# A change to a kernel

A Trainium2 kernel in raw Bass. Each change is traced through the code before it is run; then its result is given, and at the end why.

## The inputs

From the reference program:

~~~python
D_MODEL = 1024
BATCH = 1
SEQ = 256
DEPTH = 1
N_META = 16
HEAD_DIM = 64
ATTN_HEADS = (D_MODEL // 2) // HEAD_DIM
KV_HEADS = 2
GQA_GROUP = ATTN_HEADS // KV_HEADS
ATTN_WIDTH = ATTN_HEADS * HEAD_DIM
KV_WIDTH = KV_HEADS * HEAD_DIM
LRU_WIDTH = D_MODEL // 2
LRU_BLOCKS = 8
LRU_BLOCK = LRU_WIDTH // LRU_BLOCKS
LRU_C = 8.0
CONV_WIDTH = 4
WINDOW = 128
BLOCK = 128
PAD = BLOCK - N_META
MIX_WIDTH = ATTN_WIDTH + LRU_WIDTH
IN_WIDTH = ATTN_WIDTH + 2 * KV_WIDTH + 2 * LRU_WIDTH
D_FF = 4 * D_MODEL
EPS = 1e-6
NEG = -1e30
HEAD_DIM_2 = 128
N_HEADS_MOBA = 8
N_HEADS_GDN = 8
MOBA_WIDTH = N_HEADS_MOBA * HEAD_DIM_2
GDN_WIDTH = N_HEADS_GDN * HEAD_DIM_2
MOBA_BLOCK = 256
MOBA_TOPK = 3
MOBA_Q_CHUNK = 32
GDN_CHUNK = 64
ROPE_THETA = 10000.0
D_FF_2 = -(-8 * D_MODEL // (3 * 256)) * 256
PLE_DIM = 256
IN_SIZES = (MOBA_WIDTH, MOBA_WIDTH, MOBA_WIDTH, 3 * GDN_WIDTH, GDN_WIDTH,
            N_HEADS_GDN, N_HEADS_GDN, D_MODEL, D_MODEL)
IN_WIDTH_2 = int(sum(IN_SIZES))
def setup_inputs(seed=0):
    out = dict(first_inputs(seed))
    for name, value in second_inputs(seed + 1).items():
        if name != "x":
            out[name + "_2"] = value
    return out
def setup_inputs(seed=0):
    import zlib
    import numpy as np
    out = dict(_drawn_inputs(seed))
    spreads = {}
    factors = {'b_a': 30.738, 'b_x': 8.0, 'attn_sinks': 8.0}
    for name, (base, spread) in spreads.items():
        noise = np.random.default_rng([zlib.crc32(name.encode()), seed]).standard_normal(out[name].shape)
        drawn = base * np.exp(spread * noise) if base else spread * noise
        out[name] = __import__('jax').numpy.asarray(drawn.astype(out[name].dtype))
    for name, factor in factors.items():
        out[name] = (out[name] * factor).astype(out[name].dtype)
    return out
~~~

## The kernel

This version passes the check below. Parts that the changes do not touch are left out, as marked.

~~~python
from contextlib import ExitStack
import numpy as np
import concourse.bass as bass
from concourse import mybir
F32 = mybir.dt.float32
F32R = mybir.dt.float32r
ALU = mybir.AluOpType
ACT = mybir.ActivationFunctionType
AX = mybir.AxisListType.X
P = 128
D = 1024
KC = D // P
S = 256
# ... lines 14 to 24 left out
PAIRS = HEADS2 // 2
# ... lines 26 to 85 left out
    n, before = [0, 0], []
# ... lines 87 to 99 left out
EMPTIED = bank_counts()
AFTER = [[EMPTIED[min(n + 1, 2 * P_ALL - 1)][b] for n in range(2 * P_ALL)] for b in range(2)]
EMPTIED0 = [e[0] for e in EMPTIED] + [0] * 64
EMPTIED1 = [e[1] for e in EMPTIED] + [0] * 64
def along(table, at, stride, i):
    if isinstance(i, int):
        return table[at + stride * i]
    step = table[at + stride] - table[at]
    assert table[at + 2 * stride] - table[at + stride] == step
    return i * step + table[at]
# ... lines 110 to 138 left out
def build(nc, A):
    ctx = ExitStack()
    with ctx:
# ... lines 142 to 145 left out
        ps = ctx.enter_context(nc.psum_tensor("ps", [P, 8, 512], F32))
        acc, fm, ma, mb = ps[:, 0:4, :], ps[:, 4:6, :], ps[:, 6, :], ps[:, 7, :]
# ... lines 148 to 154 left out
        yTh = sb("yTh", [P, KC, S], F32R)
        yTl = sb("yTl", [P, KC, S], F32R)
# ... lines 157 to 164 left out
        R = sb("R", [P, REGION])
# ... lines 166 to 206 left out
        ga = carve(c2, KC, S)
# ... lines 208 to 216 left out
        sc = carve(c2, 6, 2, 2)
# ... lines 218 to 220 left out
        cvn = carve(c2, 6, S)
        c3 = [c2[0]]
        qk = carve(c3, 4, S)
        qr = carve(c3, 4, S)
        rot = carve(c3, 4, S)
# ... lines 226 to 230 left out
        cv = carve(c4, 6, S)
        c5 = [0]
        rk = carve(c5, 4 * S)
        sq = rk
        kbe = carve(c5, 2, P)
        kdec = carve(c5, 2, P)
        vb = carve(c5, 4, P)
# ... lines 238 to 259 left out
        gb_s = gain[:, :, :].rearrange("p a (m n) -> p (a m) n", n=S)
# ... lines 261 to 265 left out
        ident = cst[:, C_IDENT:C_TRI]
# ... lines 267 to 269 left out
        emptied = [sem("fm0_emptied"), sem("fm1_emptied")]
# ... lines 271 to 279 left out
        act_chain, dve_chain = sem("act_chain"), sem("dve_chain")
# ... lines 281 to 301 left out
        rot_out, rope_out, s2_ps, s2_max, s2_exp, s2_p, p2T_ps, p2T_a, p2T_v, o2_ps, o2_hi, o2_lo = (
            sem(n) for n in ("rope_halves", "rope_ready", "moba_scores", "moba_max", "moba_exp", "moba_p", "moba_pT",
                             "moba_pT0_ready", "moba_pT1_ready", "moba_o", "moba_o_hi", "moba_o_lo"))
        cv_out, silu_qk, silu_v, sq_out, ssq_ps, rk_out, qkn_out, gb_out, gcb_ps, t12_out, dt_out, dl_out = (
            sem(n) for n in ("gdn_conv", "gdn_silu_qk", "gdn_silu_v", "gdn_squares", "gdn_square_sums", "gdn_inv_norms", "gdn_qk_ready",
                             "gdn_g_rows", "gdn_gc_rows", "gdn_exponents", "gdn_decay_up", "gdn_decay_low"))
        vT_ps, kT_ps, kk_ps, kq_ps, attn_out, qeg_out, kv_out, A_out, inv_start, x0_out, xt0_ps, xt0_out = (
            sem(n) for n in ("gdn_v_rows", "gdn_k_rows", "gdn_kk_products", "gdn_kq_products", "gdn_attn_ready", "gdn_q_scaled", "gdn_kv_scaled", "gdn_A_ready", "inv_identity_ready",
                             "inv_x0_ready", "inv_xt0_in_psum", "inv_xt0_ready"))
        lv_p, lv_pm, lv_z, lv_x, lv_xt = ([sem(f"{n}{g}") for g in range(2)] for n in (
            "inv_p_in_psum", "inv_p_ready", "inv_z_in_psum", "inv_x_ready", "inv_xt_ready"))
        vb_out, sz_out, os_out = sem("gdn_vb_ready"), sem("gdn_gate_ready"), sem("gdn_o_copied")
# ... lines 314 to 316 left out
        tok_out = sem("token_rows_copied")
        sig_a, sig_b, mg_out, mg_hi, mg_lo = (sem(n) for n in ("gate_a_sig", "gate_b_sig", "merged", "merged_hi", "merged_lo"))
# ... lines 319 to 332 left out
        def _(sp):
# ... lines 334 to 340 left out
            def load(p, src, stride=0, i=0):
# ... lines 342 to 345 left out
                else:
                    sp.wait_ge(w_lo, along([2 * q + 2 for q in REUSE], p, stride, i))
# ... lines 348 to 409 left out
        def _(pool):
# ... lines 411 to 438 left out
                pool.dma_start(ab_w, A["w_in_2"][0][:, IN2_B:IN2_B + 16].rearrange("(k p) n -> p k n", p=P)).then_inc(small2, 16)
            pool.dma_start(dt_row[:, 0, :], A["dt_bias_2"][0].partition_broadcast(P)).then_inc(small2, 16)
            pool.dma_start(dt_row[:, 1, :], A["a_log_2"][0].partition_broadcast(P)).then_inc(small2, 16)
            pool.dma_start(gnorm, A["gdn_norm_2"][0].partition_broadcast(P)).then_inc(small2, 16)
            pool.memset(raw[:, :, 0:3], 0.0).then_inc(filled, 1)
            pool.wait_ge(mg_lo, 2)
            pool.dma_start(p_in, A["p_2"][0, 0].rearrange("(t p) n -> p t n", p=P)).then_inc(p_loaded, 16)
            for n in range(5, 9):
                gain_free(n)
                pool.dma_start(gain[:, n % 2, :], A[GAINS[n]][0].partition_broadcast(P)).then_inc(gain_loaded[n % 2], 16)
        @block.scalar
        def _(act):
            ch = Chain(act, act_chain)
            def hi(pu, stride=0, i=0):
# ... lines 453 to 456 left out
                if not isinstance(i, int):
                    assert stride % (2 * UNITS) == 0 or stride == 12
                    assert PLAN[(pu + stride) // 2] == PLAN[p]
                if isinstance(i, int):
                    pu, i, stride = pu + stride * i, 0, 0
                    p, layout = pu // 2, PLAN[pu // 2][0]
                if j == 0:
                    act.wait_ge(w_loaded[SLOT[p]], along(LOADS, p, stride // 2, i))
                if pu >= UNITS or not isinstance(i, int):
# ... lines 466 to 469 left out
            def root(src, at):
                n = src.shape[0]
                ch.link(act.activation(junk[0:n, :], src, ACT.Square, accum_out=st[0:n, at:at + 1]))
                act.activation(st[0:n, at + 4:at + 5], st[0:n, at:at + 1], ACT.Sqrt, bias=eps[0:n, 0:1], scale=1.0 / D).then_inc(stat, 1)
            pieces = [1]
            def root_of(at):
                act.activation(nst[:, at + 3:at + 4], nst[:, at + 1:at + 2], ACT.Sqrt, bias=nst[:, at + 2:at + 3], scale=1.0 / D).then_inc(stat, 1)
            def square_half(src, half, at):
                cols_ = slice(half * 512, half * 512 + 512)
                ch.link(act.activation(junk[:, cols_], src, ACT.Square, accum_out=nst[:, at + half:at + half + 1]))
                if half == 0:
                    ch.mark(act.activation(nst[:, at + 2:at + 3], nst[:, at:at + 1], ACT.Identity, bias=eps[:, 0:1], scale=1.0 / D))
# ... lines 482 to 501 left out
            act.dma_start(ident, A["cst"][:, C_IDENT:C_TRI]).then_inc(ident_loaded, 16)
# ... lines 503 to 514 left out
            act.activation(xTh[:, :, 0:META], ma[:, 0:KC * META].rearrange("p (k n) -> p k n", k=KC), ACT.Copy).then_inc(ut_hi, 1)
# ... lines 516 to 523 left out
            ins.then_inc(emptied[0], 1)
# ... lines 525 to 527 left out
            act.activation(v1[0:META, 2, :], ma[0:META, 256:384], ACT.Copy).then_inc(v1_out, 1)
# ... lines 529 to 531 left out
            act.activation(lam_t[:, 1, :], lam_t[:, 0, :], ACT.Exp, scale=-1.0).then_inc(lam_e, 1)
            act.wait_ge(filled, 4)
            for m in range(4):
                unit_wait(2 + m)
                act.activation(qT1[:, m, :], fm[:, m % 2, 0:S], ACT.Copy).then_inc(emptied[m % 2], 1)
# ... lines 537 to 547 left out
            def oT_hi(b):
                act.wait_ge(o1T_ps, b + 1)
                act.activation(yTh[:, 0:4, b * P:(b + 1) * P], ma[:, :].rearrange("p (k n) -> p k n", k=4), ACT.Copy).then_inc(o1T_hi, 1)
            act.wait_ge(filled, 4)
            for m in range(LT):
                unit_wait(6 + m)
                act.activation(xr_pad[:, m, 3:3 + T1], fm[:, m % 2, 0:T1], ACT.Copy).then_inc(emptied[m % 2], 1)
# ... lines 555 to 557 left out
            for m in range(2):
                unit_wait(10 + m)
                act.activation(gy[:, m, :], fm[:, m % 2, 0:S], ACT.Copy).then_inc(emptied[m % 2], 1)
                hi(14 + m)
            act.preload_act_table(ACT.Sigmoid)
            for m in range(LT):
                act.wait_ge(r_ps, m + 1)
                act.activation(r_g[:, m, :], fm[:, m % 2, 0:T1], ACT.Sigmoid, bias=cwb[:, m, 5:6]).then_inc(emptied[m % 2], 1)
                act.activation(i_g[:, m, :], (ma, mb)[m % 2][:, 0:T1], ACT.Sigmoid, bias=cwb[:, m, 6:7]).then_inc(i_act, 1)
            pT_copy(0)
            act.wait_ge(sp_ready, 1)
            for b in range(2):
                act.wait_ge(emptied[b], EMPTIED[GATE_UNIT][b])
            for m in range(LT):
                act.activation(th_[:, m, :], r_g[:, m, :], ACT.Tanh, scale=lam_t[:, 6, m:m + 1]).then_inc(tanh_out, 1)
            for m in range(LT):
                act.activation(a_[:, m, :], r_g[:, m, :], ACT.Exp, scale=lam_t[:, 7, m:m + 1]).then_inc(a_out, 1)
            act.wait_ge(a_out, LT)
            act.activation(a2, a_, ACT.Square).then_inc(a_out, 1)
            for m in range(2):
                unit_wait(12 + m)
                act.activation(gy[:, 2 + m, :], fm[:, m % 2, 0:S], ACT.Copy).then_inc(emptied[m % 2], 1)
# ... lines 580 to 584 left out
            for b in range(2):
                act.wait_ge(emptied[b], EMPTIED[14][b])
            act.activation(gy, gy, ACT.Gelu_apprx_tanh).then_inc(gelu_out, 1)
            act.wait_ge(rec_out, 1)
            act.activation(yTh[:, 4:8, :], gy, ACT.Copy).then_inc(rec_hi, 1)
# ... lines 590 to 607 left out
            def ffn1_hidden(fu, par, n0, stride=0, i=0):
                for j in range(2):
                    unit_wait(fu + j, stride, i)
                    act.activation(hid_t[:, j, :], fm[:, j, 0:S], ACT.Relu).then_inc(emptied[j], 1)
# ... lines 612 to 635 left out
            hi(F + 67)
            act.wait_ge(small2, 16 * 8)
            act.activation(ab_h, ab_w, ACT.Copy).then_inc(ab_hi, 1)
# ... lines 639 to 655 stand in the diff
                    for t in range(NT):
                        ins = act.activation(va[:, t, :], acc[:, t, 0:S], ACT.Copy)
                    ins.then_inc(tok_out, 1)
                hi(fu + 4, stride, a)
            def gdn_unit(c, fu, stride, a, pair):
                unit_wait(fu, stride, a)
                first = isinstance(pair, int) and pair == 0
                later = not first
                if c < 6:
                    if later:
                        act.wait_ge(cv_out, (pair - 1) * 3 + (c // 2 + 1))
                    act.activation(raw[:, c, 3:3 + S], fm[:, c % 2, 0:S], ACT.Copy).then_inc(emptied[c % 2], 1)
                elif c == 7:
                    if later:
                        act.wait_ge(sz_out, pair)
                    for t in range(NT):
                        ins = act.activation(zr[:, t, :], acc[:, t, 0:S] if first else ps[:, 6 + t, 0:S], ACT.Copy)
                    ins.then_inc(tok_out, 1)
                hi(fu + 4, stride, a)
            def gateb_unit(c, fu, stride, a, pair):
                unit_wait(fu, stride, a)
                act.activation(gb_s[:, c, :], fm[:, c % 2, 0:S], ACT.Copy).then_inc(emptied[c % 2], 1)
                hi(fu + 4, stride, a)
            def moba_stage(s, a):
# ... lines 680 to 683 left out
                            ins = act.activation(p2[:, j, lo_:hi_], sm2[:, j, lo_:hi_], ACT.Exp,
                                                 bias=st[:, 16 + 2 * n + j:17 + 2 * n + j], accum_out=st[:, 8 + 2 * n + j:9 + 2 * n + j])
                    ins.then_inc(s2_exp, 1)
# ... lines 687 to 709 stand in the diff
                        act.wait_ge(ssq_ps, a * 2 + (n + 1))
# ... lines 711 to 722 stand in the diff
                        act.activation(kdec[:, j, :], acc[:, 0, j * P:(j + 1) * P], ACT.Copy, scale=sc[:, 4, 0, j:j + 1])
                        ins = act.activation(kbe[:, j, :], acc[:, 0, (2 + j) * P:(3 + j) * P], ACT.Copy, scale=sc[:, 3, 1, j:j + 1])
                    ins.then_inc(kv_out, 1)
# ... lines 726 to 731 stand in the diff
                if s == 18:
                    act.wait_ge(so_ps, a + 1)
                    act.activation(S1, acc[:, 1, 0:256].rearrange("p (j n) -> p j n", j=2), ACT.Copy).then_inc(S1_out, 1)
                if s == 19:
                    act.wait_ge(vn_ps, a + 1)
# ... lines 737 to 742 stand in the diff
                    decays(a + 1)
                if s == 15:
                    act.wait_ge(tok_out, a + (PAIRS + 1))
                    if not (isinstance(a, int) and a == 0):
                        act.wait_ge(y_out, a)
                    act.activation(sz, zr, ACT.Silu).then_inc(sz_out, 1)
                if s == 20:
                    act.wait_ge(o_ps, a + 1)
                    act.activation(o_s, acc[:, 2, :].rearrange("p (r n) -> p r n", r=4), ACT.Copy).then_inc(os_out, 1)
                    if not (isinstance(a, int) and a == PAIRS - 1):
                        start_inverse()
            def decays(b):
                act.wait_ge(t12_out, b + 1)
                act.activation(eg, mb[:, 256:512].rearrange("p (j n) -> p j n", j=2), ACT.Exp)
                for pr in range(4):
                    c, j = pr // 2, pr % 2
                    act.activation(dt_[:, pr, :], dt_[:, pr, :], ACT.Exp, bias=sc[:, 2, c, j:j + 1])
                    ins = act.activation(dl_[:, pr, :], dl_[:, pr, :], ACT.Exp, bias=sc[:, 1, c, j:j + 1])
                ins.then_inc(dt_out, 1)
            def out_root(b):
                act.wait_ge(os_out, b + 1)
                for pr in range(4):
                    ins = act.activation(junk[:, 512 + pr * P:640 + pr * P], o_s[:, pr, :], ACT.Square, accum_out=st[:, pr:pr + 1])
                ch.link(ins)
                ch.link(act.activation(st[:, 4:8], st[:, 0:4], ACT.Ln, bias=eps[:, 0:1], scale=1.0 / P))
                act.activation(st[:, 4:8], st[:, 4:8], ACT.Exp, scale=-0.5).then_inc(og_out, 1)
            def out_hi(b):
                act.wait_ge(yT_ps, b + 1)
                dst = ybh[:, bass.ds(b * 2, 2), :].rearrange("p j (c n) -> p j c n", c=2)
                act.activation(dst, ma[:, :].rearrange("p (c j n) -> p j c n", c=2, j=2), ACT.Copy).then_inc(yb_hi, 1)
            def pair_round(weave, stage, unit, fu, a, pair, mine=0):
                before = ch.n
                for s, done in enumerate(finished(weave)):
                    stage(s, a)
                    for c in done:
                        unit(c, fu + c, 8, a, pair)
                return ch.n - before if isinstance(ch.n, int) else None
            M, G = 2 * P_MOBA, 2 * P_GDN
            for c in range(8):
                moba_unit(c, M + c, 8, 0, 0)
                if c == 1:
                    act.wait_ge(ab_out, 1)
                    act.activation(g_all[:, 0, :, :], ma[:, 256:288].rearrange("p (t n) -> p t n", t=2)[:, :, 0:8], ACT.Sigmoid).then_inc(ab_act, 1)
                    ch.link(act.activation(tmp16[:, 1, :], tmp16[:, 0, :], ACT.Abs))
                    act.activation(tmp16[:, 2, :], tmp16[:, 1, :], ACT.Exp, scale=-1.0).then_inc(ab_act, 1)
# ... lines 788 to 790 left out
            act.activation(g_all[:, 2, :, :], gcs[:, 0], ACT.Copy, scale=-1.0)
# ... lines 792 to 797 left out
            start_inverse()
            pair_round(GDN_WEAVE, gdn_stage, gdn_unit, G + 8, 0, 1)
            for i in rounds(act, 2, ch, 4):
# ... lines 801 to 817 stand in the diff
            act.activation(pT_h.rearrange("p k (t n) -> p t k n", t=2), ma[:, :].rearrange("p (t k n) -> p t k n", t=2, k=2),
                           ACT.Copy).then_inc(pT_hi, 1)
            def ple_rows(t):
                unit_wait(2 * P_PLE + 1)
                act.activation(e_row[:, t, :], high[:, 2 * t:2 * t + 2, :].rearrange("p b n -> p (b n)"), ACT.Copy).then_inc(emptied[t], 1)
# ... lines 823 to 838 left out
            def silu_gate(fu, stride=0, i=0, k=0):
                for j in range(2):
# ... lines 841 to 843 left out
                    act.activation(gate_s[:, j, :], fm[:, j, 0:S], ACT.Silu).then_inc(swi_a, 1)
# ... lines 845 to 851 left out
            for t in range(NT):
                ch.link(act.activation(junk[:, :], e_row[:, t, :], ACT.Square, accum_out=st[:, 16 + t:17 + t]))
# ... lines 854 to 863 left out
            act.activation(st[:, 20:22], st[:, 16:18], ACT.Sqrt, bias=eps[:, 0:1], scale=1.0 / D).then_inc(e_root, 1)
# ... lines 865 to 876 left out
            for n in range(2 * NT):
# ... lines 878 to 881 left out
                act.activation(u[:, n // 2, n % 2 * 512:n % 2 * 512 + 512], acc[:, n, :], ACT.Sigmoid).then_inc(fin_sig, 1)
        @block.vector
        def _(dve):
# ... lines 885 to 887 left out
            def lo(pu, stride=0, i=0):
# ... lines 889 to 896 left out
                TT(split_view(wl, pu % UNITS, layout), raw_unit(SLOT[p], j, layout),
                   split_view(wh, pu % UNITS, layout).bitcast(F32), ALU.subtract).then_inc(w_lo, 1)
# ... lines 899 to 913 left out
            def piece_lo(n, off=0):
# ... lines 915 to 917 left out
                TT(xTl[:, ks, off + t * P:off + (t + 1) * P], acc[:, n, :].rearrange("p (k n) -> p k n", n=P),
                   xTh[:, ks, off + t * P:off + (t + 1) * P].bitcast(F32), ALU.subtract).then_inc(ut_lo, 1)
# ... lines 920 to 950 left out
            TT(xTl[:, :, 0:META], ma[:, 0:KC * META].rearrange("p (k n) -> p k n", k=KC), xTh[:, :, 0:META].bitcast(F32),
               ALU.subtract).then_inc(ut_lo, 1)
# ... lines 953 to 996 left out
            def oT_lo(b):
                dve.wait_ge(o1T_hi, b + 1)
                TT(yTl[:, 0:4, b * P:(b + 1) * P], ma[:, :].rearrange("p (k n) -> p k n", k=4),
                   yTh[:, 0:4, b * P:(b + 1) * P].bitcast(F32), ALU.subtract).then_inc(o1T_lo, 1)
            def convolve(q):
                for b in range(2):
                    dve.wait_ge(emptied[b], AFTER[b][7 + 2 * q])
# ... lines 1004 to 1040 left out
            TT(yTl[:, 4:8, :], gy, yTh[:, 4:8, :].bitcast(F32), ALU.subtract).then_inc(rec_lo, 1)
# ... lines 1042 to 1059 left out
            def ffn1_hidden(fu, par, n0, stride=0, i=0):
                for j in range(2):
                    lo(fu + j + 4, stride, i)
                    dve.wait_ge(emptied[j], along(AFTER[j], fu + j, stride, i))
# ... lines 1064 to 1066 left out
                for j in range(2):
                    k = i * (stride // 2) + 2 * n0 + j + 1
                    dve.wait_ge(hid_hi, k)
                    TT(hid_l[:, par, j, :], hid_q[:, j, :], hid_h[:, par, j, :].bitcast(F32), ALU.subtract).then_inc(hid_lo, 1)
# ... lines 1071 to 1092 left out
            TT(ab_l, ab_w, ab_h.bitcast(F32), ALU.subtract).then_inc(ab_lo, 1)
            def pair_unit(c, fu, stride, a, pair):
                lo(fu + 4, stride, a)
            def rope(b):
                cosb = cst[:, C_COS:C_SIN].unsqueeze(1).to_broadcast([P, 4, S])
                sinb = cst[:, C_SIN:C_END].unsqueeze(1).to_broadcast([P, 4, S])
                dve.wait_ge(rot_out, b + 1)
                TT(qr, qk, cosb, ALU.mult)
                link(TT(rot, rot, sinb, ALU.mult))
                TT(qr, qr, rot, ALU.add).then_inc(rope_out, 1)
            def moba_stage(s, a):
# ... lines 1104 to 1129 left out
                if s == 4:
                    dve.wait_ge(o2_hi, a + 1)
                    TT(yTl[:, bass.ds(a * 2, 2), :], ma[:, :].rearrange("p (j n) -> p j n", j=2),
                       yTh[:, bass.ds(a * 2, 2), :].bitcast(F32), ALU.subtract).then_inc(o2_lo, 1)
# ... lines 1134 to 1138 left out
            def conv_pair(q, fu, stride, a, b):
                for n in range(2):
                    dve.wait_ge(emptied[n], along(AFTER[n], fu + 2 * q + 1, stride, a))
                if not (isinstance(b, int) and b == 0):
                    dve.wait_ge(silu_v if q == 2 else silu_qk, b)
                for m in (2 * q, 2 * q + 1):
                    ins = TS(cvn[:, m, :], raw[:, m, 0:S], cw[:, 0, m:m + 1], None, ALU.mult)
                for tap in range(1, 4):
                    link(ins)
                    for m in (2 * q, 2 * q + 1):
                        ins = STT(cvn[:, m, :], raw[:, m, tap:tap + S], cw[:, tap, m:m + 1], cvn[:, m, :], ALU.mult, ALU.add)
                ins.then_inc(cv_out, 1)
# ... lines 1151 to 1156 left out
            def grow(x, n, odd, z):
                v = half_blocks(x, n, odd)
                return TT(v, v, z, ALU.subtract)
            def gdn_stage(s, a):
                if s == 1:
                    for n, q in enumerate((1, 0)):
                        dve.wait_ge(rk_out, a * 2 + (n + 1))
                        x = cv[:, 2 * q:2 * q + 2, :].rearrange("p a b -> p (a b)")
                        TT(x, x, rk[:, q * 512:(q + 1) * 512], ALU.mult).then_inc(qkn_out, 1)
                final = isinstance(a, int) and a == PAIRS - 1
                if s == 3:
                    dve.wait_ge(kk_ps, a + 1)
                    dve.wait_ge(dt_out, a + 1)
                    for pr in range(4):
                        ins = STT(A_[:, pr, :], acc[:, 1, pr * P:(pr + 1) * P], sc[:, 0, pr // 2, pr % 2:pr % 2 + 1], dl_[:, pr, :], ALU.mult, ALU.mult)
# ... lines 1172 to 1178 left out
                if s == 4:
                    dve.wait_ge(kq_ps, a + 1)
                    STT(attnT, rows4(acc[:, 2, :]), SC2, dt_, ALU.mult, ALU.mult).then_inc(attn_out, 1)
                    STT(qeg, cv[:, 0:2, P:2 * P], SC2, eg, ALU.mult, ALU.mult).then_inc(qeg_out, 1)
                if s == 8 and not (isinstance(a, int) and a == PAIRS - 1):
                    dve.wait_ge(kv_out, a + 1)
                    dve.wait_ge(qeg_out, a + 1)
                    prepare(a + 1)
                if s == 10 and not (isinstance(a, int) and a == PAIRS - 1):
                    exponents(a + 1)
                if 5 <= s < 17 and s % 2 == 1:
                    lv = (s - 5) // 2 + 1
                    for g in range(2):
# ... lines 1192 to 1213 left out
                if s == 11 and not (isinstance(a, int) and a == 0):
                    out_rows(a - 1)
                if s == 14 and not (isinstance(a, int) and a == 0):
                    out_lo(a - 1)
            def prepare(b):
                link(dve.tensor_copy(sc, g_all[:, 0:6, :, bass.ds(b * 2, 2)]))
                gsrc = sc[:, 5, :, :].rearrange("p c j -> p (c j)").unsqueeze(2).to_broadcast([P, 4, P])
                dve.tensor_copy(gb, gsrc).then_inc(gb_out, 1)
            def exponents(b):
                dve.wait_ge(gcb_ps, b + 1)
                TT(dt_, rows4(mb[:, :]), spread(cst[:, C_MUP:C_MLOW]), ALU.add)
                TT(dl_, spread(cst[:, C_MLOW:C_LEV]), rows4(mb[:, :]), ALU.subtract).then_inc(t12_out, 1)
            def out_rows(b):
                dve.wait_ge(og_out, b + 1)
                dve.wait_ge(sz_out, b + 1)
                for pr in range(4):
                    ins = STT(y_[:, pr, :], o_s[:, pr, :], st[:, 4 + pr:5 + pr], gnorm, ALU.mult, ALU.mult)
                link(ins)
                TT(y_, y_, sz.rearrange("p t (j n) -> p (t j) n", j=2), ALU.mult).then_inc(y_out, 1)
            def out_lo(b):
# ... lines 1234 to 1236 left out
                TT(dst, ma[:, :].rearrange("p (c j n) -> p j c n", c=2, j=2), hi_, ALU.subtract).then_inc(yb_lo, 1)
            def pair_round(weave, stage, unit, fu, a, pair):
                late = []
                for s, done in enumerate(finished(weave)):
# ... lines 1241 to 1244 left out
                    for c in late:
                        unit(c, fu + c, 8, a, pair)
                    late = []
            M, G = 2 * P_MOBA, 2 * P_GDN
            for c in range(8):
                pair_unit(c, M + c, 8, 0, 0)
                if c == 1:
                    dve.wait_ge(abT_ps, 1)
                    x_dt = tmp16[:, 0, :].rearrange("p (t n) -> p t n", t=2)
                    TT(x_dt, ma[:, 256:288].rearrange("p (t n) -> p t n", t=2)[:, :, 8:16],
# ... lines 1255 to 1265 left out
            TT(g_all[:, 6, :, :], gcs[:, 1], g_all[:, 1, :, :], ALU.subtract).then_inc(gc_ready, 1)
# ... lines 1267 to 1276 left out
            dve.wait_ge(sig_a, 1)
            for m in range(KC):
                pu = 2 * P_PROJA + m
                dve.wait_ge(unit_done, pu + 1)
                TT(ga[:, m, :], ga[:, m, :], fm[:, m % 2, 0:S], ALU.mult).then_inc(emptied[m % 2], 1)
# ... lines 1282 to 1287 stand in the diff
            for m in range(KC):
                pu = 2 * P_PROJB + m
                dve.wait_ge(unit_done, pu + 1)
                ins = TT(gb_s[:, m, :], gb_s[:, m, :], fm[:, m % 2, 0:S], ALU.mult)
                ins.then_inc(emptied[m % 2], 1)
# ... lines 1293 to 1301 stand in the diff
            TT(pT_l.rearrange("p k (t n) -> p t k n", t=2), ma[:, :].rearrange("p (t k n) -> p t k n", t=2, k=2),
               pT_h.rearrange("p k (t n) -> p t k n", t=2).bitcast(F32), ALU.subtract).then_inc(pT_lo, 1)
            add_rows(5, 0)
# ... lines 1305 to 1316 left out
            def hid2_mul(fu, stride=0, i=0, k=0):
                for j in range(2):
# ... lines 1319 to 1323 left out
                    TT(hid2[:, j, :], gate_s[:, j, :], (ma, mb)[j][:, 0:S], ALU.mult).then_inc(swi_m, 1)
                    lo(fu + j + 4, stride, i)
                for j in range(2):
                    n = i * (stride // 3) + 2 * k + j + 1
                    dve.wait_ge(swi_hi, n)
                    TT(hid2_l[:, j, :], hid2[:, j, :], hid2_h[:, j, :].bitcast(F32), ALU.subtract).then_inc(swi_lo, 1)
# ... lines 1330 to 1360 left out
        def _(pe):
# ... lines 1362 to 1364 left out
            def bank_ready(j, pu, stride=0, i=0):
                n = along((EMPTIED0, EMPTIED1)[j], pu, stride, i)
                if not isinstance(n, int) or n > 0:
                    pe.wait_ge(emptied[j], n)
# ... lines 1369 to 1492 left out
            for b in range(2):
                pe.wait_ge(emptied[b], EMPTIED[6][b])
# ... lines 1495 to 1500 left out
            for m in range(LT):
                pe.wait_ge(xc_ready, m // 2 + 1)
                pe.wait_ge(emptied[m % 2], EMPTIED[GATE_UNIT][m % 2] - LT // 2 + m // 2)
# ... lines 1504 to 1508 left out
                mm((ma, mb)[m % 2][:, 0:T1], wx_bd[:, m, :], xc[:, m, :], start=True, stop=True).then_inc(r_ps, 1)
# ... lines 1510 to 1515 left out
            for b in range(2):
                pe.wait_ge(emptied[b], EMPTIED[14][b])
# ... lines 1518 to 1569 left out
            for t in range(NT):
                last = pe.transpose(ma[:, 256 + t * 16:256 + (t + 1) * 16], junk[0:16, t * P:(t + 1) * P], ident[0:16, 0:16])
# ... lines 1572 to 1579 left out
            def moba_stage(s, a):
                if s == 1:
                    pe.wait_ge(rope_out, a + 1)
                    pe.wait_ge(tok_out, a + 1)
# ... lines 1584 to 1587 left out
                if s == 2 and isinstance(a, int) and a == PAIRS - 1:
                    g_rows(0)
                if s == 3:
                    pe.wait_ge(s2_p, a + 1)
                    for j in range(2):
                        for c in range(3):
                            last = pe.transpose(acc[:, 2 + j, c * P:(c + 1) * P], p2[:, j, c * P:(c + 1) * P], ident)
                    last.then_inc(p2T_ps, 1)
                if s == 4:
                    pe.wait_ge(p2T_a, a + 1)
                    pe.wait_ge(p2T_v, a + 1)
                    for j in range(2):
                        hd = slice(j * P, (j + 1) * P)
                        mm(ma[:, j * 256:j * 256 + P], va[:, 0, hd], pT2[:, j, 256:384], start=True, stop=True)
                        mm(ma[:, j * 256 + P:(j + 1) * 256], va[:, 0, hd], pT2[:, j, 0:P], start=True, stop=False)
                        last = mm(ma[:, j * 256 + P:(j + 1) * 256], va[:, 1, hd], pT2[:, j, P:2 * P], start=False, stop=True)
                    last.then_inc(o2_ps, 1)
            def gdn_stage(s, a):
                if s == 1:
                    for n, q in enumerate((1, 0)):
# ... lines 1608 to 1619 stand in the diff
                        c, j = pr // 2, pr % 2
                        k = cv[:, 2 + j, c * P:(c + 1) * P]
                        last = mm(acc[:, 1, pr * P:(pr + 1) * P], k, k, start=True, stop=True)
                    last.then_inc(kk_ps, 1)
                    for pr in range(4):
                        c, j = pr // 2, pr % 2
                        last = pe.transpose(acc[:, 0, pr * P:(pr + 1) * P], cv[:, 2 + j, c * P:(c + 1) * P], ident)
                    last.then_inc(kT_ps, 1)
                    for pr in range(4):
                        c, j = pr // 2, pr % 2
                        last = mm(acc[:, 2, pr * P:(pr + 1) * P], cv[:, 2 + j, c * P:(c + 1) * P], cv[:, j, c * P:(c + 1) * P], start=True, stop=True)
# ... lines 1631 to 1640 stand in the diff
                        pe.wait_ge(xt0_out, a + 1)
                        pe.wait_ge(kv_out, a + 1)
                    for g in range(2):
# ... lines 1644 to 1648 left out
                if 5 <= s < 17 and s % 2 == 0:
                    lv = (s - 5) // 2 + 1
                    for g in range(2):
# ... lines 1652 to 1656 left out
                        for j in range(2):
                            pr = 2 * g + j
                            last = mm(acc[:, 1 + g, j * P:(j + 1) * P], X_[:, pr, :], PM_[:, pr, :], start=True, stop=True)
                        if lv < 6:
                            for j in range(2):
                                pr = 2 * g + j
                                last = mm(acc[:, 1 + g, (2 + j) * P:(3 + j) * P], PM_[:, pr, :], X_[:, pr, :], start=True, stop=True)
                        last.then_inc(lv_z[g], 1)
# ... lines 1665 to 1670 stand in the diff
                        last = mm(acc[:, 0, j * P:(j + 1) * P], kbe[:, j, :], XT_[:, 2 + j, :], start=True, stop=True)
                    last.then_inc(uw_ps, 1)
                if s == 18:
# ... lines 1674 to 1679 left out
                if s == 19:
                    pe.wait_ge(S1_out, a + 1)
                    pe.wait_ge(nw_out, a + 1)
                    for j in range(2):
                        out = acc[:, 3, (2 + j) * P:(3 + j) * P]
                        mm(out, XT_[:, 2 + j, :], vb[:, 2 + j, :], start=True, stop=False)
# ... lines 1686 to 1693 left out
                    last.then_inc(o_ps, 1)
                if s == 9 and not (isinstance(a, int) and a == PAIRS - 1):
                    pe.wait_ge(tok_out, a + (PAIRS + 1))
# ... lines 1697 to 1702 stand in the diff
                for pr in range(4):
                    last = mm(mb[:, pr * P:(pr + 1) * P], gb[:, pr, :], tri, start=True, stop=True)
                last.then_inc(gcb_ps, 1)
            def out_transposes(b):
                pe.wait_ge(y_out, b + 1)
                for pr in range(4):
                    last = pe.transpose(ma[:, pr * P:(pr + 1) * P], y_[:, pr, :], ident)
                last.then_inc(yT_ps, 1)
            def norm_banks_free(a):
                def free():
                    if isinstance(a, int) and a == 0:
                        pe.wait_ge(o2_lo, PAIRS)
# ... lines 1715 to 1718 left out
            def pair_round(weave, stage, kinds, fu, a):
                if weave is GDN_WEAVE:
                    steps = pair_steps(kinds, fu, 8, a, (ma[:, 0:S], mb[:, 0:S]), norm_banks_free(a))
# ... lines 1722 to 1734 left out
            pe.wait_ge(o2_lo, PAIRS)
            for m in range(KC):
                run(fm_steps(2 * P_PROJA + m, yTh, yTl, 0, S))
                if m == 4:
                    out_transposes(3)
# ... lines 1740 to 1749 stand in the diff
                    last = pe.transpose(ma[:, (2 * t + k) * P:(2 * t + k + 1) * P], p_in[:, t, k * P:(k + 1) * P], ident)
# ... lines 1751 to 1756 stand in the diff
            pe.wait_ge(emptied[1], EMPTIED1[2 * P_PLE])
            acc_unit(2 * P_PLE, pT_h[:, 0, :], pT_l[:, 0, :], True, False, into=high)
            transposes(u, u_ready, 11, range(2))
# ... lines 1760 to 1777 left out
            gates, ups = (fm[:, 0, 0:S], fm[:, 1, 0:S]), (ma[:, 0:S], mb[:, 0:S])
            pe.wait_ge(emptied[0], EMPTIED0[F2])
            slice_up(F2, gates, swi_a, None)
            pe.wait_ge(emptied[1], EMPTIED1[F2])
# ... lines 1782 to 1808 left out
def kernel(**inputs):
# ... lines 1810 to 1819 left out
    aps["cst"] = nc.dram_tensor("constants_dram", table.shape, F32, kind="ExternalInput").ap()
# ... lines 1821 to 1824 left out
~~~

## The check

Each version is built for the chip and then run in the instruction-level simulator with its race detector on. The run must end, and the outputs must be finite and agree with the reference within bounds. A version can fail by a data race, a semaphore race, a deadlock, NaN or inf, wrong values, a read of memory that it has not written, or a refusal by the build. The simulator fills memory that was never written with NaN and refuses most reads of bytes that still belong to an earlier tile.

## Change 1, to the kernel above

~~~diff
--- before.py
+++ after.py
@@ -639,17 +639,19 @@
             act.activation(dt_row[:, 1, :], dt_row[:, 1, :], ACT.Exp).then_inc(ab_act, 1)
             act.wait_ge(ab_ps, 1)
             act.activation(junk[0:16, 0:S], ma[0:16, 0:S], ACT.Copy).then_inc(ab_sb, 1)
+            def rope_halves(fu, stride, a):
+                act.wait_ge(emptied[0], along(EMPTIED0, fu, stride, a))
+                act.wait_ge(emptied[1], along(EMPTIED1, fu, stride, a))
+                act.activation(rot[0:64, :, :], qk[64:128, :, :], ACT.Copy)
+                act.activation(rot[64:128, :, :], qk[0:64, :, :], ACT.Copy).then_inc(rot_out, 1)
             def moba_unit(c, fu, stride, a, pair):
                 unit_wait(fu, stride, a)
                 if c < 4:
                     act.wait_ge(rope_out, pair) if not (isinstance(pair, int) and pair == 0) else None
                     act.activation(qk[:, c, :], fm[:, c % 2, 0:S], ACT.Copy).then_inc(emptied[c % 2], 1)
                 elif c < 6:
-                    if c == 4:
-                        act.wait_ge(emptied[0], along(EMPTIED0, fu, stride, a))
-                        act.wait_ge(emptied[1], along(EMPTIED1, fu, stride, a))
-                        act.activation(rot[0:64, :, :], qk[64:128, :, :], ACT.Copy)
-                        act.activation(rot[64:128, :, :], qk[0:64, :, :], ACT.Copy).then_inc(rot_out, 1)
+                    if c == 4 and isinstance(pair, int):
+                        rope_halves(fu, stride, a)
                     act.activation(ga[:, bass.ds(pair * 2 + (c - 4), 1), :].rearrange("p a n -> p (a n)"),
                                    fm[:, c % 2, 0:S], ACT.Copy).then_inc(emptied[c % 2], 1)
                 elif c == 7:
@@ -687,23 +689,31 @@
                 if s == 3:
                     act.wait_ge(p2T_ps, a + 1)
                     act.activation(pT2[:, 0, :], acc[:, 2, 0:384], ACT.Copy).then_inc(p2T_a, 1)
+                    if not isinstance(a, int):
+                        rope_halves(2 * P_MOBA + 12, 8, a)
                 if s == 4:
                     act.wait_ge(o2_ps, a + 1)
                     act.activation(yTh[:, bass.ds(a * 2, 2), :], ma[:, :].rearrange("p (j n) -> p j n", j=2), ACT.Copy).then_inc(o2_hi, 1)
                     if isinstance(a, int) and a == PAIRS - 1:
                         decays(0)
+                        silu_keys(0)
+            def silu_keys(b):
+                act.wait_ge(cv_out, b * 3 + 2)
+                act.activation(cv[:, 0:4, :], cvn[:, 0:4, :], ACT.Silu).then_inc(silu_qk, 1)
+                act.wait_ge(silu_qk, b + 1)
+                for q in (1, 0):
+                    act.activation(sq[:, q * 512:(q + 1) * 512], cv[:, 2 * q:2 * q + 2, :].rearrange("p a b -> p (a b)"),
+                                   ACT.Square).then_inc(sq_out, 1)
+            def silu_values(b):
+                act.wait_ge(cv_out, b * 3 + 3)
+                act.activation(cv[:, 4:6, :], cvn[:, 4:6, :], ACT.Silu).then_inc(silu_v, 1)
             def start_inverse():
                 act.activation(X_, ident.unsqueeze(1).to_broadcast([P, 4, P]), ACT.Copy).then_inc(inv_start, 1)
             def gdn_stage(s, a):
                 if s == 0:
-                    act.wait_ge(cv_out, a * 3 + 2)
-                    act.activation(cv[:, 0:4, :], cvn[:, 0:4, :], ACT.Silu).then_inc(silu_qk, 1)
-                    act.wait_ge(silu_qk, a + 1)
-                    for q in (1, 0):
-                        act.activation(sq[:, q * 512:(q + 1) * 512], cv[:, 2 * q:2 * q + 2, :].rearrange("p a b -> p (a b)"),
-                                       ACT.Square).then_inc(sq_out, 1)
-                    act.wait_ge(cv_out, a * 3 + 3)
-                    act.activation(cv[:, 4:6, :], cvn[:, 4:6, :], ACT.Silu).then_inc(silu_v, 1)
+                    if not (isinstance(a, int) and a == 0):
+                        silu_keys(a)
+                    silu_values(a)
                 if s == 1:
                     act.preload_act_table_set("natural_log_exp_and_others")
                     for n, q in enumerate((1, 0)):
@@ -711,12 +721,6 @@
                         rq = rk[:, q * 512:(q + 1) * 512]
                         ch.link(act.activation(rq, acc[:, q, :], ACT.Ln, bias=eps[:, 0:1]))
                         act.activation(rq, rq, ACT.Exp, scale=-0.5).then_inc(rk_out, 1)
-                if s == 2:
-                    act.wait_ge(vT_ps, a + 1)
-                    for pr in range(4):
-                        c, j = pr // 2, pr % 2
-                        ins = act.activation(vb[:, pr, :], acc[:, 3, pr * P:(pr + 1) * P], ACT.Copy, scale=sc[:, 0, c, j:j + 1])
-                    ins.then_inc(vb_out, 1)
                 if s == 3:
                     act.wait_ge(kT_ps, a + 1)
                     for j in range(2):
@@ -726,6 +730,11 @@
                 if s == 4:
                     act.wait_ge(xt0_ps, a + 1)
                     act.activation(XT_, acc[:, 3, :].rearrange("p (r n) -> p r n", r=4), ACT.Copy).then_inc(xt0_out, 1)
+                    act.wait_ge(vT_ps, a + 1)
+                    for pr in range(4):
+                        c, j = pr // 2, pr % 2
+                        ins = act.activation(vb[:, pr, :], ma[:, pr * P:(pr + 1) * P], ACT.Copy, scale=sc[:, 0, c, j:j + 1])
+                    ins.then_inc(vb_out, 1)
                 if s == 17:
                     act.wait_ge(uw_ps, a + 1)
                     act.activation(u0, acc[:, 3, 0:256].rearrange("p (j n) -> p j n", j=2), ACT.Copy).then_inc(u0_out, 1)
@@ -737,6 +746,8 @@
                     act.activation(vn, acc[:, 3, 256:512].rearrange("p (j n) -> p j n", j=2), ACT.Copy).then_inc(vn_out, 1)
                 if s == 7 and not (isinstance(a, int) and a == 0):
                     out_root(a - 1)
+                if s == 8 and isinstance(a, int) and a == PAIRS - 1:
+                    act.activation(ga, ga, ACT.Sigmoid).then_inc(sig_a, 1)
                 if s == 14 and not (isinstance(a, int) and a == 0):
                     out_hi(a - 1)
                 if s == 13 and not (isinstance(a, int) and a == PAIRS - 1):
@@ -801,17 +812,20 @@
                 pair_round(GDN_WEAVE, gdn_stage, gdn_unit, G + 8, i + 1, i + 2)
             pair_round(GDN_WEAVE, gdn_stage, gateb_unit, G + 8, 3, 0)
             out_root(3)
-            act.activation(ga, ga, ACT.Sigmoid).then_inc(sig_a, 1)
-            act.wait_ge(emptied[0], EMPTIED0[2 * P_PROJA])
-            act.wait_ge(emptied[1], EMPTIED1[2 * P_PROJA])
-            act.activation(gb_s, gb_s, ACT.Sigmoid).then_inc(sig_b, 1)
+            def merged_hi(q):
+                act.wait_ge(mg_out, 2 * q + 2)
+                act.activation(yTh[:, 2 * q:2 * q + 2, :], gb_s[:, 2 * q:2 * q + 2, :], ACT.Copy).then_inc(mg_hi, 1)
             for n in range(16):
                 hi(2 * P_PROJA + n + 4)
                 if n == 4:
                     out_hi(3)
-            for q in range(2):
-                act.wait_ge(mg_out, 4 * q + 4)
-                act.activation(yTh[:, 4 * q:4 * q + 4, :], gb_s[:, 4 * q:4 * q + 4, :], ACT.Copy).then_inc(mg_hi, 1)
+                if n == 5:
+                    act.wait_ge(emptied[0], EMPTIED0[2 * P_PROJA])
+                    act.wait_ge(emptied[1], EMPTIED1[2 * P_PROJA])
+                    act.activation(gb_s, gb_s, ACT.Sigmoid).then_inc(sig_b, 1)
+                if n in (10, 12, 14):
+                    merged_hi((n - 10) // 2)
+            merged_hi(3)
             for n in range(6):
                 hi(2 * P_OUT2 + n + 4)
             act.wait_ge(pT_ps, 1)
@@ -1282,6 +1296,9 @@
                 lo(pu + 4)
                 if m == 4:
                     out_lo(3)
+            def merged_lo(q):
+                dve.wait_ge(mg_hi, q + 1)
+                TT(yTl[:, 2 * q:2 * q + 2, :], gb_s[:, 2 * q:2 * q + 2, :], yTh[:, 2 * q:2 * q + 2, :].bitcast(F32), ALU.subtract).then_inc(mg_lo, 1)
             dve.wait_ge(sig_b, 1)
             dve.wait_ge(emptied[0], EMPTIED0[2 * P_PROJB])
             dve.wait_ge(emptied[1], EMPTIED1[2 * P_PROJB])
@@ -1293,9 +1310,10 @@
                 dve.wait_ge(emptied[m % 2], AFTER[m % 2][pu])
                 TT(gb_s[:, m, :], gb_s[:, m, :], ga[:, m, :], ALU.add).then_inc(mg_out, 1)
                 lo(pu + 4)
-            for q in range(2):
-                dve.wait_ge(mg_hi, q + 1)
-                TT(yTl[:, 4 * q:4 * q + 4, :], gb_s[:, 4 * q:4 * q + 4, :], yTh[:, 4 * q:4 * q + 4, :].bitcast(F32), ALU.subtract).then_inc(mg_lo, 1)
+                if m in (3, 5):
+                    merged_lo((m - 3) // 2)
+            for q in (2, 3):
+                merged_lo(q)
             for n in range(6):
                 lo(2 * P_OUT2 + n + 4)
             dve.wait_ge(pT_hi, 1)
@@ -1608,12 +1626,6 @@
                         pe.wait_ge(sq_out, a * 2 + (n + 1))
                         pe.wait_ge(tok_out, PAIRS + 1)
                         mm(acc[:, q, :], ones[:, :], sq[:, q * 512:(q + 1) * 512], start=True, stop=True).then_inc(ssq_ps, 1)
-                if s == 2:
-                    pe.wait_ge(silu_v, a + 1)
-                    for pr in range(4):
-                        c, j = pr // 2, pr % 2
-                        last = pe.transpose(acc[:, 3, pr * P:(pr + 1) * P], cv[:, 4 + j, c * P:(c + 1) * P], ident)
-                    last.then_inc(vT_ps, 1)
                 if s == 3:
                     pe.wait_ge(qkn_out, a * 2 + 2)
                     for pr in range(4):
@@ -1631,10 +1643,18 @@
                     last.then_inc(kq_ps, 1)
                 if s == 4:
                     pe.wait_ge(x0_out, a + 1)
-                    pe.wait_ge(vb_out, a + 1)
                     for pr in range(4):
                         last = pe.transpose(acc[:, 3, pr * P:(pr + 1) * P], X_[:, pr, :], ident)
                     last.then_inc(xt0_ps, 1)
+                    pe.wait_ge(silu_v, a + 1)
+                    if isinstance(a, int) and a == 0:
+                        pe.wait_ge(o2_lo, PAIRS)
+                    else:
+                        pe.wait_ge(tok_out, a + (PAIRS + 1))
+                    for pr in range(4):
+                        c, j = pr // 2, pr % 2
+                        last = pe.transpose(ma[:, pr * P:(pr + 1) * P], cv[:, 4 + j, c * P:(c + 1) * P], ident)
+                    last.then_inc(vT_ps, 1)
                 if 5 <= s < 17 and s % 2 == 1:
                     lv = (s - 5) // 2 + 1
                     if lv == 1:
@@ -1665,6 +1685,7 @@
                 if s == 17:
                     for g in range(2):
                         pe.wait_ge(lv_xt[g], a * 6 + 6)
+                    pe.wait_ge(vb_out, a + 1)
                     for j in range(2):
                         mm(acc[:, 3, j * P:(j + 1) * P], XT_[:, j, :], vb[:, j, :], start=True, stop=True)
                     for j in range(2):
@@ -1697,6 +1718,7 @@
                     g_rows(a + 1)
                 if s == 13 and not (isinstance(a, int) and a == 0):
                     pe.wait_ge(tok_out, a + (PAIRS + 1))
+                    pe.wait_ge(vb_out, a + 1)
                     out_transposes(a - 1)
             def g_rows(b):
                 pe.wait_ge(gb_out, b + 1)
@@ -1740,10 +1762,10 @@
             pe.wait_ge(yb_lo, PAIRS)
             for m in range(KC):
                 run(fm_steps(2 * P_PROJB + m, ybh, ybl, 0, S))
-            pe.wait_ge(mg_lo, 1)
             for k in range(4):
+                pe.wait_ge(mg_lo, k // 2 + 1)
                 acc_unit(2 * P_OUT2 + k, yTh[:, k, :], yTl[:, k, :], k == 0, False)
-            pe.wait_ge(mg_lo, 2)
+            pe.wait_ge(mg_lo, 3)
             pe.wait_ge(p_loaded, 16)
             for t in range(NT):
                 for k in range(2):
@@ -1751,6 +1773,7 @@
             last.then_inc(pT_ps, 1)
             for k in range(4, 6):
                 acc_unit(2 * P_OUT2 + k, yTh[:, k, :], yTl[:, k, :], False, False)
+            pe.wait_ge(mg_lo, 4)
             acc_tail(range(2 * P_OUT2 + 6, 2 * P_OUT2 + 8), [(yTh[:, k, :], yTl[:, k, :]) for k in range(6, 8)])
             pe.wait_ge(pT_lo, 1)
             pe.wait_ge(emptied[0], EMPTIED0[2 * P_PLE])
~~~

### Trace

1. The diff in order.
- ACT: `rope_halves` is factored out. For integer `pair` it runs at c == 4, otherwise in moba stage 3. It touches qk, rot, `emptied` and `rot_out`.
- ACT moba stage 4, last pair: adds `silu_keys(0)` (cvn, cv, sq; `silu_qk`, `sq_out`).
- ACT gdn stage 0: split into keys (a > 0) and values.
- ACT gdn stage 2: vb block removed. Stage 4 now copies vb from `ma` instead of acc bank 3.
- ACT gdn stage 8, last pair: sigmoid of `ga` moved in.
- ACT tail: sigmoid of `gb_s` moved to n == 5. `merged_hi` now works on four pieces of two chunks (`mg_out`, `mg_hi`).
- DVE: `merged_lo` works on four pieces, so `mg_lo` runs to 4 instead of 2.
- PE: v transposes go to `ma` at stage 4. `vb_out` waits are at 17 and 13. `mg_lo` waits become 1, 2, 3, 4.

2. rope_halves. In a middle trip the call is `rope_halves(2 * P_MOBA + 12, 8, a)`. In a round with fu = M + 8, unit c == 4 has index M + 12, so the table argument is the same. The halves need qk from units 0 to 3 of the new pair. ACT writes those earlier in its queue only if the weave finishes them by stage 3. The waits on `emptied` with `along(EMPTIED0, ...)` cover completion. The weave table is left out. The last moba round calls `gdn_unit`, and its a is an integer, so no extra rope is issued there. Round a = 0 depends on whether it is peeled, and `isinstance(pair, int)` matches `isinstance(a, int)` either way. Nothing printed goes wrong.

3. silu_keys(0). ACT now waits for `cv_out` ≥ 2 in moba stage 4 of pair 3. DVE makes that by `conv_pair(0)` and `conv_pair(1)`, which wait for `emptied` from units 0 to 3, copied by ACT. If a unit among these were placed after stage 4, ACT would wait on its own later work. `finished(MOBA_WEAVE)` is left out, so this cannot be decided. Writes to cv and to sq (region offset 0) could cover moba buffers. ACT waits for `o2_ps` = 4 first, which means PE has read pT2 and va for the last pair. The exact offsets are left out. Squares are issued after `act.wait_ge(silu_qk, b + 1)`, so the same-engine read is ordered.

4. The value transposes. PE writes `ma` at stage 4 for a = 0 after `o2_lo` ≥ 4, which is DVE's last read of the moba output. ACT's `o2_hi` read precedes it through DVE's wait on `o2_hi`. For a > 0, `tok_out` ≥ a + 5 says the z rows of pair a have left banks 6 and 7. Does anything older still hold `ma`? `out_lo(a - 2)` read it at stage 14 of the earlier round, before those z rows, if the free callback (partly left out) guards them. ACT reads four [128,128] blocks after `vT_ps`, a legal PSUM read into SBUF.

5. Next writers of `ma`: `out_transposes(a - 1)` at stage 13 waits `vb_out` ≥ a + 1, which closes that overlap. The next z unit could come before 13 only if the weave says so, and its free waits are partly hidden. Consumers of vb: stage 17 waits `vb_out` ≥ a + 1, and stage 19 follows it on PE. XT_ transposes in acc bank 3 formerly needed the vb copy to be finished. Now v is not in that bank, so the removed `vb_out` wait has no reader to protect there. The earlier round's bank 3 reads (`vn_out`) precede `o_ps` through PE's stage 20 needs, which are hidden in part.

6. sigmoid of `ga` at stage 8 of a = 3. ga was written by ACT in the moba rounds, long before, with later ACT work waited on between. DVE reads after `sig_a` ≥ 1. No open question remains.

7. sigmoid of `gb_s` at n == 5. ACT waits `emptied` to the count at 2*P_PROJA, so its own copies of gate b are complete. `hi(PROJA + 9)` before it needs only PE progress through PROJA, which rests on DVE's `ga` products. DVE reaches `sig_b` after that loop, so no cycle appears.

8. Merge progress. DVE at m = 3 adds chunk 3, runs `lo(PROJB + 7)`, whose hi is n = 11, then waits `mg_hi` ≥ 1. ACT gives this at n = 10 after `mg_out` ≥ 2 (m = 0, 1). At m = 5 it wants `mg_hi` ≥ 2, given at n = 12 after `mg_out` ≥ 4. The hi at n = 14 needs unit PROJB + 6 at most. `merged_hi(3)` needs `mg_out` 8, added at m = 7. No deadlock here. yTh chunks 0 and 1 are overwritten after PROJB unit 1 was consumed, so PROJA's reads of yTh on PE are past.

9. PE consumers: k = 0, 1 wait 1; k = 2, 3 wait 2; k = 4, 5 wait 3; the tail waits 4. These match pieces of two chunks.

10. Who else waits on `mg_lo`? The Pool block has `pool.wait_ge(mg_lo, 2)`, and no hunk alters it. Formerly 2 was the final value, meaning every read of `gb_s` and `ga` was over. Now 2 comes from `merged_lo(1)` at m = 5, with chunks 4 to 7 not yet split and chunks 6 and 7 not yet added.

11. What does Pool do after it? It loads p_in, then for n = 5 `gain_free(n)` and `pool.dma_start(gain[:, n % 2, :], ...)`, which is gain[:, 1, :]. And `gb_s = gain[:, :, :].rearrange("p a (m n) -> p (a m) n", n=S)`: with 1024 columns and n = 256, gain[:, 1, :] is exactly gb_s chunks 4 to 7. So after `mg_lo` = 2 the DMA writes the bytes that `TT(gb_s[:, m, :], gb_s[:, m, :], ga[:, m, :], ALU.add)` for m = 6, 7, ACT's `merged_hi(2)`, `merged_hi(3)` and DVE's `merged_lo(2)`, `merged_lo(3)` still use.

12. Could `gain_free(5)` hold it? Its body is left out. By name it frees the slot from gain 3, whose use would predate the gates placed in the same buffer. The printed line tied to the merge is only the `mg_lo` wait. The DMA of gain 5 needs nothing from PE or DVE after that, as far as printed. The following load n = 6 goes to gain[:, 0, :], chunks 0 to 3, finished by then. p_in is also written early, and its place is not printed.

13. Weighing. The stale Pool threshold leaves the gain DMA unordered against reads and writes of gb_s chunks 4 to 7, on every schedule, unless the hidden `gain_free` waits for something after the merge. The weave question in step 3 is only possible. A race report should come before any wrong values from the overwritten gate rows. The forecast is a data race.

Verdict before the run: it fails with a data race (chance of passing: 7 in 100).

### Result

The version failed with a data race.

~~~text
RaceCondition: Single-core race (core 0)
WRITE(R) without proper synchronization with prior op READ(R) which is Activation instruction #422, but this WRITE is only synchronized with Activation instructions through #421.
Prior Instruction I-1032 : ACT Activation wait:S[gdn_v_rows]>=1 out=[dt.float32@R_set+1536:[[16128, 128], [1, 128]]] in=[dt.float32@ps_set+3072:[[4096, 128], [1, 128]], 0, dt.float32@R_set+4736:[[16128, 128], [1, 1]], 0] func=ActivationFunctionType.Copy 
Current Instruction I-2396 : DVE TensorCopy wait:S[gdn_q_scaled]>=1 out=[dt.float32@R_set+4736:[[16128, 128], [1, 24]]] in=[dt.float32@R_set+4098:[[16128, 128], [8, 12], [1, 2]]]  update:S[dve_chain]++1
~~~

## Trying a fix

The message sets ACT #422 (I-1032) against DVE's I-2396. I-1032 waits `gdn_v_rows`>=1, writes vb at 1536 and reads its scale at 4736. I-2396 copies 24 values to 4736: `prepare(1)` rewriting `sc`. The change moved the vb copies from ACT stage 2 to stage 4, after `kv_out`. DVE stage 8 waits only `kv_out` and `qeg_out`, which no longer cover them; #421 is likely the XT_ copy before them. The repair needs a `vb_out` wait before `prepare`, leaving the copies where the change put them. The regrouped merge left another stale threshold, named in steps 10 and 11: Pool's `mg_lo` 2 was the end and is now half way, before gain[:, 1, :] is reloaded. It has to become 4.

~~~diff
--- before.py
+++ after.py
@@ -442,5 +442,5 @@
             pool.dma_start(gnorm, A["gdn_norm_2"][0].partition_broadcast(P)).then_inc(small2, 16)
             pool.memset(raw[:, :, 0:3], 0.0).then_inc(filled, 1)
-            pool.wait_ge(mg_lo, 2)
+            pool.wait_ge(mg_lo, 4)
             pool.dma_start(p_in, A["p_2"][0, 0].rearrange("(t p) n -> p t n", p=P)).then_inc(p_loaded, 16)
             for n in range(5, 9):
@@ -1197,4 +1197,5 @@
                 if s == 8 and not (isinstance(a, int) and a == PAIRS - 1):
                     dve.wait_ge(kv_out, a + 1)
+                    dve.wait_ge(vb_out, a + 1)
                     dve.wait_ge(qeg_out, a + 1)
                     prepare(a + 1)
~~~

`vb_out` rises once per pair on the last vb copy, so a + 1 orders all four scale reads before `prepare`. Those copies need only PE and ACT stage 4, so DVE at stage 8 should close no cycle. PE waits for `p_loaded` after `mg_lo` 3, and the fourth merge piece needs nothing from PE beyond PROJB. What remains is the z unit of round 0 reusing `ma`, whose ordering rests partly on left-out waits. Chance of passing: 80 in 100.

The patched version passed the check.

The run confirms that the two waits together pass; neither was tested alone, and the patched version was not run on a chip. The `vb_out` wait cures the reported race and keeps the change; `mg_lo` 4 also holds the p_in load until the last piece. "Need only PE and ACT stage 4" is false: PE also has `pe.wait_ge(silu_v, a + 1)`, which rests on DVE's `cv_out`. The printed ACT stage 4 puts the XT_ copy directly before the vb copies, which fits #421; the DVE wait that reaches it is left out. The try's words on PROJB rest on left-out lines.

## Why change 1 failed

The rule comes from the code and the message: an increment covers no later instruction on its queue. In the passing kernel the vb copies stood before the stage 3 copies on ACT's strict FIFO queue, so `kv_out` covered them.

The Trainium skill's architecture page says that engines run unsynchronized except through semaphores, so a chip has the same hazard. How often the timing would let it show was not measured.

The trace in hindsight. The outcome was reached by another cause. Steps 10 to 13 blamed the stale `pool.wait_ge(mg_lo, 2)` and the gain DMA; the message names `sc`. That Pool threshold was changed to 4 in the patched version, so it does not have that fault; as a race of its own it is not run, and it rests on the left-out `gain_free`.

Steps 4 and 5 followed the moved vb copy's `ma` input and vb output but left out its third operand, `sc[:, 0, c, j:j + 1]`, and `prepare(a + 1)`. Steps 2 and 3 rested on the left-out weave. The patched version keeps `silu_keys(0)` and passes, so the deadlock doubt of step 3 is settled for the simulator.

To carry over. When a compute instruction is moved later on its queue, list every operand it reads, the scale and bias included, and check that each later overwriter on another engine is ordered, directly or through a chain of waits, after a semaphore raised by a compute instruction or a drain of that queue at or after the new place. When a semaphore's increments are split into more pieces, check its waiters on every engine.
